# A change to a kernel

A Trainium2 kernel in raw Bass. Each change is traced through the code before it is run; then its result is given, and at the end why.

## The inputs

From the reference program:

~~~python
D_MODEL = 1024
BATCH = 1
SEQ = 256
DEPTH = 2
D_MIX = D_MODEL
CONV_CH = D_MIX // 2
SGU_CH = D_MIX - CONV_CH
CONV_GROUPS = 8
SGU_HEADS = 4
SGU_HEAD_DIM = SGU_CH // SGU_HEADS
CONV_WIDTH = 31
CHUNK = 128
D_IN = 2 * CONV_CH + 2 * SGU_CH
D_FF = 2816
N_EXPERTS = 8
TOP_K = 2
N_DENSE = (DEPTH + 1) // 2
N_MOE = DEPTH // 2
EPS = 1e-6
DEPTH_2 = 1
N_META = 16
BLOCK = 128
PAD = BLOCK - N_META
HEAD_DIM = 64
SB_HEADS = 8
SB_WIDTH = SB_HEADS * HEAD_DIM
SWA_Q_HEADS = 16
SWA_KV_HEADS = 2
SWA_GROUP = SWA_Q_HEADS // SWA_KV_HEADS
SWA_WIDTH = SWA_Q_HEADS * HEAD_DIM
SWA_KV_WIDTH = SWA_KV_HEADS * HEAD_DIM
WINDOW = 128
ROPE_THETA = 10000.0
RMS_EPS = 1e-6
SPLITS = (SB_WIDTH, SB_WIDTH, SB_WIDTH, SWA_WIDTH, SWA_KV_WIDTH, SWA_KV_WIDTH, SB_WIDTH, SWA_WIDTH, D_MODEL, D_MODEL)
IN_COLS = sum(SPLITS)
_drawn_inputs = setup_inputs
def setup_inputs(seed=0):
    out = dict(first_inputs(seed))
    for name, value in second_inputs(seed + 1).items():
        if name != "x":
            out[name + "_2"] = value
    return out
def setup_inputs(seed=0):
    import zlib
    import numpy as np
    out = dict(_drawn_inputs(seed))
    spreads = {}
    factors = {'conv_nb': 3.478,
     'sgu_nb': 3.863,
     'norm_gain_2': 7.977,
     'attn_sinks_2': 8.0,
     'final_norm_gain_2': 2.707}
    for name, (base, spread) in spreads.items():
        noise = np.random.default_rng([zlib.crc32(name.encode()), seed]).standard_normal(out[name].shape)
        drawn = base * np.exp(spread * noise) if base else spread * noise
        out[name] = __import__('jax').numpy.asarray(drawn.astype(out[name].dtype))
    for name, factor in factors.items():
        out[name] = (out[name] * factor).astype(out[name].dtype)
    return out
~~~

## The kernel

This version passes the check below. Parts that the changes do not touch are left out, as marked.

~~~python
import numpy as np
import concourse.bass as bass
from concourse import mybir
F32 = mybir.dt.float32
F32R = mybir.dt.float32r
BF16 = mybir.dt.bfloat16
I32 = mybir.dt.int32
ALU = mybir.AluOpType
ACT = mybir.ActivationFunctionType
AX = mybir.AxisListType
P = 128
T = 256
NB = T // P
D = 1024
KT = D // P
CC = 512
# ... lines 17 to 30 left out
RAWS, SPLITS = 4, 3
# ... lines 32 to 35 left out
TW = 352
QUADS, STEPS = 4, 8
STACK = T + 4 * (STEPS - 1)
STACK_COL = 16 + 2 * TAPS
WIDE = (384, 320)
# ... lines 41 to 50 left out
HD = 64
SBH, SWH, KVH = 8, 16, 2
SBW = SBH * HD
SWW = SWH * HD
# ... lines 55 to 76 left out
    before = (i[:, None] < i[None, :]).astype(float)
    e = np.arange(NE)
    earlier = np.tile((e[None, :] < e[:, None]).astype(float).reshape(1, -1), (P, 1))
# ... lines 80 to 87 left out
    half = HD // 2
# ... lines 89 to 101 left out
def model_program(nc, a, out):
# ... lines 103 to 139 left out
    yT_hi, yT_lo = xTm_hi[:, :, 0:T], xTm_lo[:, :, 0:T]
    gain = place("gain", [P, D], F32)
    small = place("small", [P, 2 * P], F32)
    ident, iota = small[:, 0:P], small[:, P:2 * P]
    eps = place("eps", [P, 1], F32)
    sumsq = place("sumsq", [P, NB], F32)
    first_sum = place("first_sum", [P, 8], F32)
    std = place("std", [P, NB], F32)
    rstd = place("rstd", [P, NB], F32)
# ... lines 149 to 157 left out
    xn = nc.alloc_sbuf_tensor_at("xn", [P, NB, D], F32, offset=R0)
# ... lines 159 to 178 left out
    cols = place("cols", [P, STACK_COL + 2 * QUADS * STEPS], F32, cur)
# ... lines 180 to 220 left out
    earlier = croute[:, P:P + NE * NE].rearrange("p (a b) -> p a b", a=NE)
# ... lines 222 to 252 left out
    z_sw = place("z_sw", [P, SWW // P, T], F32, spare)
# ... lines 254 to 280 left out
    rden = place("rden", [P, 8, 4], F32, cur)
# ... lines 282 to 298 left out
    ps = nc.alloc_psum_tensor("ps", [P, 8, 512], F32)
# ... lines 300 to 318 left out
    std_made, rstd_made, xn_made = sem("std_made"), sem("rstd_made"), sem("xn_made")
    xt_filled, xt_hi, xt_lo = sem("xt_filled"), sem("xt_hi"), sem("xt_lo")
    acc_ready, x_made = sem("acc_ready"), sem("x_made")
    def xn_count(n, b, half=1):
        if n == 6:
            return 24 + 2 * b + half + 1
        return (4 * n if n < 4 else 18) + 2 * b + half + 1
# ... lines 326 to 351 left out
    y_added, out_half = sem("y_added"), sem("out_half")
# ... lines 353 to 360 left out
    HC = CC // 2
# ... lines 362 to 411 left out
        before = 16 * MOE0 // RAWS if s < RAWS else 0
# ... lines 413 to 437 left out
    def make_high(act, c):
# ... lines 439 to 442 left out
        nc.scalar.activation(high[:, c % SPLITS, 0:n], raw[:, c % RAWS, 0:n], ACT.Copy).then_inc(hi_made, 1)
# ... lines 444 to 448 left out
    def keep_warm(bank, count):
        for _ in range(count):
            nc.tensor.transpose(ps[:, bank, 0:P], ident, ident)
    def three(out, xh, xl, wh, wl, first, last):
        nc.tensor.matmul(out, xh, wh, start=first, stop=False)
        nc.tensor.matmul(out, xh, wl, start=False, stop=False)
        return nc.tensor.matmul(out, xl, wh, start=False, stop=last)
    def half_by_half(hT, lT, tiles, s, acc_of, b, starts=False):
        wh, wl = (slot_view(r, s, len(tiles), D) for r in (high, low))
        for half in range(2):
            c = slice(half * 512, half * 512 + 512)
            for n, t in enumerate(tiles):
                mm = three(ps[:, acc_of(b, half), :], hT[:, t, b * P:b * P + P], lT[:, t, b * P:b * P + P], wh[:, n, c], wl[:, n, c],
                           starts, n == len(tiles) - 1)
            if half == 0:
                mm.then_inc(acc_ready, 1)
        return mm
    def row_product(hT, lT, tiles, s, acc_of, blocks, first, last, rings=None, done=None):
        hr, lr = rings or (high, low)
        wh, wl = (slot_view(r, s, len(tiles), D) for r in (hr, lr))
        def products(n, t, b):
            for half in range(2):
                c = slice(half * 512, half * 512 + 512)
                mm = three(ps[:, acc_of(b, half), :], hT[:, t, b * P:b * P + P], lT[:, t, b * P:b * P + P],
                           wh[:, n, c], wl[:, n, c], first and n == 0, last and n == len(tiles) - 1)
            return mm
        if done is not None:
            for b in range(blocks):
                for n, t in enumerate(tiles):
# ... lines 478 to 481 left out
        for n, t in enumerate(tiles):
# ... lines 483 to 489 left out
    NORMS = 7
# ... lines 491 to 505 left out
    y_ready, merged_made, x2_made, out_written = sem("y_ready"), sem("merged_made"), sem("x2_made"), sem("out_written")
# ... lines 507 to 521 left out
    SB_OUT = (6, 7, 2, 3)
    SW_OUT = (0, 1, 4, 5)
    def tile_of(c):
        return next(n for n, cs in enumerate(TILE_CHUNKS) if c in cs)
    def input_source(c):
# ... lines 527 to 529 left out
        rows = slice(0, 4 * P) if c == first else slice(4 * P, 8 * P)
# ... lines 531 to 533 left out
        w, n = ((a["w_branch_sb_2"], n) if n < BCH_SB else (a["w_branch_swa_2"], n - BCH_SB)
                if n < BCH_SB + BCH_SW else (a["w_out_2"], n - BCH_SB - BCH_SW))
        return w[0, 2 * n * P:(2 * n + 2) * P, :].rearrange("(t p) n -> p t n", p=P)
    def scores_bank(h):
        return 2 * (h % 2)
    def by_head(b):
        return qkv[:, b, 0:SWW].rearrange("p (t q) -> p t q", q=P)
    def keys_seen(b):
# ... lines 542 to 547 stand in the diff
                sp.wait_ge(w_used, chunk(n_items, 0) - 4)
                sp.dma_start(gain_b[:, :], a["norm_gain_2"][0:1, :].to_broadcast([P, D])).then_inc(gain_b_landed, 16)
            if c < RAWSB:
                sp.wait_ge(w_used, chunk(n_items, 0) - (7, 6, 6)[c])
            else:
                sp.wait_ge(blo_made, c - RAWSB + 1)
            src = input_source(c) if c < BCH_IN else branch_source(c)
            sp.dma_start(slot_view(rawb, c % RAWSB, src.shape[1], src.shape[2]), src).then_inc(wb_landed[c % RAWSB], 16)
# ... lines 556 to 562 stand in the diff
        pool.wait_ge(region_free, 1)
        pool.dma_start(csec[:, :], a["c_second"]).then_inc(second_landed, 16)
        pool.dma_start(masks[:, :], a["c_masks"]).then_inc(second_landed, 16)
        pool.dma_start(sinks[:, :], a["attn_sinks_2"][0:1, :].to_broadcast([P, SWH])).then_inc(second_landed, 16)
        pool.memset(sbkTm[:, :, :, :], 0.0).then_inc(sbkm_made, 1)
        pool.wait_ge(second_landed, 48)
        pool.tensor_copy(sbm[:, :], masks[:, 0:P]).then_inc(masks_made, 1)
        pool.tensor_copy(swm[:, :, :], masks[:, P:5 * P].rearrange("p (b n) -> p b n", b=NB)).then_inc(masks_made, 1)
        pool.tensor_copy(identb[:, :], ident).then_inc(masks_made, 1)
        pool.tensor_copy(sums[:, :], csec[:, 0:2 * P]).then_inc(masks_made, 1)
    def second_meta_keys(pool):
# ... lines 574 to 576 left out
        for r in range(2):
            rows = slice(64 * r, 64 * r + 64)
            pool.tensor_copy(sbkTm[rows, :, r, :], sbkT[rows, :, T:TM]).then_inc(sbkm_made, 1)
            pool.wait_ge(sbkm_made, r + 2)
    def second_scalar(act, n_items, prepare, norm_std, xt_high, finish):
        steps = [0]
        def step(ins):
            steps[0] += 1
            ins.then_inc(act_steps, 1)
            act.wait_ge(act_steps, steps[0])
        def high2(c):
# ... lines 588 to 592 left out
            nc.scalar.activation(highb[:, c % SPLITS, :], rawb[:, c % RAWSB, :], ACT.Copy).then_inc(bhi_made, 1)
        def read(n, b, func=ACT.Copy):
            pair = {ZB: lambda: z_sb[:, 2 * b:2 * b + 2, :], Z0: lambda: z_sw[:, 2 * b:2 * b + 2, :],
                    Z1: lambda: z_sw[:, 4 + 2 * b:6 + 2 * b, :], B0: lambda: gsig[:, 0, 2 * b:2 * b + 2, :],
# ... lines 597 to 609 left out
        def key_tile(t):
# ... lines 611 to 614 left out
            nc.scalar.activation(sbkT[:, t, :], ps[:, K_BANKS[t], 0:TM], ACT.Copy).then_inc(kt_made, 1)
        def query_tile(t):
# ... lines 617 to 620 left out
            nc.scalar.activation(sbqT[:, t, :], ps[:, Q_BANKS[t], 0:T], ACT.Copy, scale=HD ** -0.5).then_inc(qt_made, 1)
        def sb_log(p):
# ... lines 623 to 626 left out
            nc.scalar.activation(sb_x[:, u, :, :], sb_x[:, u, :, :], ACT.Exp, scale=-1.0)
            step(nc.scalar.activation(sb_xm[0:META, u, :], sb_xm[0:META, u, :], ACT.Exp, scale=-1.0))
            nc.scalar.activation(sb_x[:, u, :, :], sb_x[:, u, :, :], ACT.Ln, bias=one[:, 0:1]).then_inc(sb_log_made, 1)
            nc.scalar.activation(sb_xm[0:META, u, :], sb_xm[0:META, u, :], ACT.Ln, bias=one[0:META, 0:1]).then_inc(sb_log_made, 1)
        def m_high(p):
# ... lines 632 to 637 left out
            nc.scalar.activation(m_hi[:, :, :], sb_x[:, u, :, :], ACT.Copy).then_inc(m_hi_made, 1)
            nc.scalar.activation(mm_hi[:, :], sb_xm[:, u, :], ACT.Copy).then_inc(m_hi_made, 1)
# ... lines 640 to 644 left out
        def query_fill(n):
            act.wait_ge(qk_filled, n + 2)
            nc.scalar.activation(swqT[:, 2 * n:2 * n + 2, :], ps[:, 2 - n % 2, :].rearrange("p (t n) -> p t n", t=2), ACT.Copy,
                                 scale=HD ** -0.5).then_inc(qk_act, 1)
        def sw_exp(h):
# ... lines 650 to 653 left out
            for n in range(4):
                nc.scalar.activation(prob[:, u, n, keys], prob[:, u, n, keys], ACT.Exp,
                                     bias=nmax[:, u, n:n + 1], accum_out=den[:, u, n:n + 1]).then_inc(prob_made, 1)
            nc.scalar.activation(esink[:, u, :], esink[:, u, :], ACT.Exp).then_inc(prob_made, 1)
        def pt_first(h):
# ... lines 659 to 661 left out
            nc.scalar.activation(pt[:, 2 * (h % 2), :], ps[:, PT_BANK, :], ACT.Copy).then_inc(pt_act, 1)
        def sw_high(b):
            act.wait_ge(swz_made, b + 1)
            nc.scalar.activation(osT_hi[:, :, b * P:b * P + P], by_head(b), ACT.Copy).then_inc(ot_hi, 1)
        def sb_high():
            act.wait_ge(sbz_made, 1)
            nc.scalar.activation(sbT_hi[:, :, :], osb[:, :, :], ACT.Copy).then_inc(ot_hi, 1)
        def merged_high(j):
            act.wait_ge(merged_made, 4 + j + 1)
            nc.scalar.activation(yT_hi[:, 2 * j:2 * j + 2, :], merged[:, 2 * j:2 * j + 2, :], ACT.Copy).then_inc(xt_hi, 1)
        high2(0)
        act.wait_ge(w_used, chunk(n_items, 0) - 8)
        nc.scalar.activation(xTm_hi[:, :, T:TM], f(mT_hi[:, :, :]), ACT.Copy).then_inc(mt_split, 1)
        high2(1)
        finish(n_items, last=True)
        prepare(ACT.Sqrt)
        high2(2)
        for b in range(NB):
            junk, rows = ps[:, 4:6, :], lambda t: t[:, b, :].rearrange("p (h n) -> p h n", h=2)
            act.wait_ge(moe_added, 2 * b + 2)
            nc.scalar.activation(junk, rows(x), ACT.Square, accum_out=first_sum[:, b:b + 1]).then_inc(sumsq_made[b], 1)
            act.wait_ge(sumsq_made[b], 5)
            step(nc.scalar.activation(first_sum[:, 2 + b:3 + b], first_sum[:, b:b + 1], ACT.Identity, bias=first_sum[:, 6:7], scale=EPS / D))
            act.wait_ge(xn_made, GAINED + b + 1)
            nc.scalar.activation(junk, rows(xn), ACT.Square, accum_out=sumsq[:, b:b + 1]).then_inc(sumsq_made[b], 1)
            act.wait_ge(sumsq_made[b], 6)
            nc.scalar.activation(std[:, b:b + 1], sumsq[:, b:b + 1], ACT.Sqrt, bias=first_sum[:, 2 + b:3 + b], scale=1.0 / D).then_inc(std_made, 1)
        xt_high(4, 0, V_BANKS)
        xt_high(4, 1, V_BANKS)
        for b in range(NB):
            nc.scalar.activation(first_sum[:, 4 + b:5 + b], first_sum[:, b:b + 1], ACT.Sqrt, bias=eps[:, 0:1], scale=1.0 / D).then_inc(std_made, 1)
# ... lines 693 to 712 left out
        nc.scalar.activation(meta_v[0:META, SBW:], ps[0:META, FILL[0], 2 * KVW:4 * KVW], ACT.Copy).then_inc(mv_read, 1)
# ... lines 714 to 757 left out
        for b in range(NB):
            part = z_sw[:, :, b * P:b * P + P]
            nc.scalar.activation(part, part, ACT.Silu).then_inc(silu2_made, 1)
# ... lines 761 to 773 left out
        for c in range(27, 33):
            high2(c)
        merged_high(0)
        merged_high(1)
        high2(33)
        merged_high(2)
        merged_high(3)
        high2(34)
# ... lines 782 to 795 stand in the diff
                dve.wait_ge(w_used, chunk(n_items, 0) - (3, 2, 2)[c])
            dve.wait_ge(bhi_made, c + 1)
            nc.vector.tensor_tensor(lowb[:, c % SPLITS, :], rawb[:, c % RAWSB, :], f(highb[:, c % SPLITS, :]),
                                    ALU.subtract).then_inc(blo_made, 1)
        def rotate(rows, src, heads, n):
            half = HD // 2
            v3 = src.rearrange("p (h d) -> p h d", h=heads)
            tmp = rtmp[0:rows, 0:heads * HD].rearrange("p (h d) -> p h d", h=heads)
# ... lines 804 to 807 left out
            return nc.vector.tensor_tensor(v3, v3, tmp, ALU.add)
# ... lines 809 to 826 left out
        def sb_m(p):
            s, meta, u = SB_BANK[p % 2], SB_META[p % 2], p % 2
            dve.wait_ge(sb_log_made, 2 * p + 2)
            nc.vector.scalar_tensor_tensor(sb_x[:, u, :, :], ps[:, s:s + 2, 0:3 * P], 0.0, sb_x[:, u, :, :], ALU.max, ALU.add).then_inc(sb_m_made, 1)
            nc.vector.scalar_tensor_tensor(sb_xm[0:META, u, :], ps[0:META, meta, :], 0.0, sb_xm[0:META, u, :], ALU.max, ALU.add).then_inc(sb_m_made, 1)
# ... lines 832 to 847 left out
        def sw_max(h):
# ... lines 849 to 858 left out
            for n in range(4):
                scores = ps[:, s + n % 2, n // 2 * T + keys.start:n // 2 * T + T]
                nc.vector.tensor_tensor_reduce(out=prob[:, u, n, keys], in0=scores, in1=swm[:, b, keys], scale=1.0, scalar=NEG,
                                               op0=ALU.add, op1=ALU.max, accum_out=mx[:, u, n:n + 1]).then_inc(max_made, 1)
# ... lines 863 to 866 left out
        def sw_den(h):
            u = h % 2
            dve.wait_ge(prob_made, EXPS * (h + 1))
            step(nc.vector.tensor_tensor(rden[:, h, :], den[:, u, :], esink[:, u, :], ALU.add))
            nc.vector.reciprocal(rden[:, h, :], rden[:, h, :]).then_inc(den_made, 1)
            dve.wait_ge(den_made, h + 1)
            keys = keys_seen(half_step(h)[0])
            nc.vector.tensor_tensor(prob[:, u, :, keys], prob[:, u, :, keys],
                                    rden[:, h, :].rearrange("p (n o) -> p n o", o=1).to_broadcast([P, 4, T - keys.start]),
# ... lines 876 to 887 left out
        def sw_gate(b):
            dve.wait_ge(silu2_made, b + 1)
            dve.wait_ge(swo_made, 4 * b + 4)
            nc.vector.tensor_tensor(by_head(b), by_head(b), z_sw[:, :, b * P:b * P + P], ALU.mult).then_inc(swz_made, 1)
# ... lines 892 to 977 left out
        for j in range(4):
            dve.wait_ge(bw_used, BCH_IN + BCH_SB)
            dve.wait_ge(gsig_made, 1)
            part = slice(2 * j, 2 * j + 2)
            nc.vector.tensor_tensor(merged[:, part, :], ps[:, SB_OUT[j], :].rearrange("p (t n) -> p t n", t=2), gsig[:, 0, part, :],
# ... lines 983 to 985 left out
        def add_branch(j):
            part = slice(2 * j, 2 * j + 2)
            g2 = gsig[:, 1, part, :]
# ... lines 989 to 995 left out
            nc.vector.tensor_tensor(merged[:, part, :], merged[:, part, :], g2, ALU.add).then_inc(merged_made, 1)
        add_branch(0)
        merged_low(0)
        add_branch(1)
        merged_low(1)
        add_branch(2)
        low2(32)
        merged_low(2)
        add_branch(3)
# ... lines 1005 to 1022 stand in the diff
            return tuple(slot_view(r, c % SPLITS, rows, width) for r in (highb, lowb))
        def meta_values(c, bank, first, rows, width):
            pe.wait_ge(blo_made, c + 1)
            wh, wl = wide(c, rows, width)
            for k in range(rows):
                kt = 4 * (c % 2) + k if rows == 4 else k
                mm = three(ps[0:META, bank, first:first + width], xTm_hi[:, kt, T:TM], xTm_lo[:, kt, T:TM], wh[:, k, :], wl[:, k, :],
                           kt == 0, kt == KT - 1)
            return mm
        def meta_high(c):
            pe.wait_ge(bhi_made, c + 1)
            wh, _ = wide(c)
# ... lines 1035 to 1038 left out
        def meta_low(c):
            pe.wait_ge(blo_made, c + 1)
            _, wl = wide(c)
            for k in range(4):
                kt = 4 * c + k
                mm = nc.tensor.matmul(ps[0:META, 3, 0:W2], xTm_hi[:, kt, T:TM], wl[:, k, :], start=False, stop=kt == KT - 1)
            return mm
        def block(c, b, rows=4, width=W2):
            wh, wl = wide(c, rows, width)
            second_half = c == TILE_CHUNKS[tile_of(c)][-1]
            for k in range(rows):
                kt = 4 * second_half + k if rows == 4 else k
                mm = three(ps[:, FILL[b], 0:width], yT_hi[:, kt, b * P:b * P + P], yT_lo[:, kt, b * P:b * P + P],
                           wh[:, k, :], wl[:, k, :], kt == 0, kt == KT - 1)
            return mm
        def turned_block(c, b):
            wh, wl = wide(c)
            second_half = c == TILE_CHUNKS[tile_of(c)][-1]
            for k in range(4):
                kt = 4 * second_half + k
                for t in range(2):
                    o, chans = ps[:, FILL[b], t * T:t * T + T], slice((2 * b + t) * P, (2 * b + t) * P + P)
                    nc.tensor.matmul(o, wh[:, k, chans], yT_hi[:, kt, :], start=kt == 0 and t == 0, stop=False, **mmx)
                    nc.tensor.matmul(o, wh[:, k, chans], yT_lo[:, kt, :], start=False, stop=False, **mmx)
                    mm = nc.tensor.matmul(o, wl[:, k, chans], yT_hi[:, kt, :], start=False, stop=kt == KT - 1, **mmx)
# ... lines 1064 to 1081 left out
        def values():
            o = ps[:, FILL[0], 0:W2]
            for c in range(2):
                pe.wait_ge(xt_hi, 16 + c + 1)
                wh, _ = wide(c)
                for k in range(4):
                    nc.tensor.matmul(o, yT_hi[:, 4 * c + k, 0:P], wh[:, k, :], start=c == 0 and k == 0, stop=False)
            for c in range(2):
                pe.wait_ge(xt_lo, 16 + c + 1)
                wh, wl = wide(c)
                for k in range(4):
                    nc.tensor.matmul(o, yT_hi[:, 4 * c + k, 0:P], wl[:, k, :], start=False, stop=False)
                    mm = nc.tensor.matmul(o, yT_lo[:, 4 * c + k, 0:P], wh[:, k, :], start=False, stop=c == 1 and k == 3)
# ... lines 1095 to 1098 left out
        def columns(c, banks, width):
            pe.wait_ge(blo_made, c + 1)
            wh, wl = wide(c)
            for t in range(4):
                if not c % 2 and banks[t] in FILL:
                    pe.wait_ge(tile_read, FILL.index(banks[t]) + 1)
                for k in range(4):
                    kt = 4 * (c % 2) + k
                    o, cols = ps[:, banks[t], 0:width], slice(t * P, t * P + P)
                    nc.tensor.matmul(o, wh[:, k, cols], xTm_hi[:, kt, 0:width], start=kt == 0, stop=False)
                    nc.tensor.matmul(o, wh[:, k, cols], xTm_lo[:, kt, 0:width], start=False, stop=False)
                    mm = nc.tensor.matmul(o, wl[:, k, cols], xTm_hi[:, kt, 0:width], start=False, stop=kt == KT - 1)
# ... lines 1111 to 1224 left out
        def sw_output(h):
# ... lines 1226 to 1236 left out
            for kb in range(2):
                rows = slice(0, META if b == 0 and kb == 0 else P)
                for r in range(2):
                    cols = slice((2 * r + kb) * P, (2 * r + kb) * P + P)
# ... lines 1241 to 1243 left out
        def branch_chunk(c, tiles, hT, lT, banks, first, done=None):
            wh, wl = wide(c, 2, D)
            for m in range(KT):
                o, chans = ps[:, banks[m // 2], m % 2 * T:m % 2 * T + T], slice(m * P, m * P + P)
                for n, t in enumerate(tiles):
                    nc.tensor.matmul(o, wh[:, n, chans], hT[:, t, :], start=first and n == 0 and m % 2 == 0, stop=False, **mmx)
                    nc.tensor.matmul(o, wh[:, n, chans], lT[:, t, :], start=False, stop=False, **mmx)
                    mm = nc.tensor.matmul(o, wl[:, n, chans], hT[:, t, :], start=False, stop=False, **mmx)
# ... lines 1252 to 1313 left out
        for n in range(BCH_SB):
            c = BCH_IN + n
            pe.wait_ge(blo_made, c + 1)
            branch_chunk(c, (2 * n, 2 * n + 1), sbT_hi, sbT_lo, SB_OUT, n == 0).then_inc(bw_used, 1)
# ... lines 1318 to 1323 left out
        c0 = CHUNKS2 - BCH_OUT
        def out_products(c, n, b, half):
            wh, wl = wide(c, 2, D)
            t = 2 * (c - c0) + n
            cols = slice(half * 512, half * 512 + 512)
            return three(ps[:, SB_OUT[2 * b + half], :], yT_hi[:, t, b * P:b * P + P], yT_lo[:, t, b * P:b * P + P],
                         wh[:, n, cols], wl[:, n, cols], t == 0, t == KT - 1)
        pe.wait_ge(merged_made, 4)
        for c in (c0, c0 + 1):
            pe.wait_ge(blo_made, c + 1)
            pe.wait_ge(xt_lo, 20 + c - c0 + 1)
            for b in range(NB):
                for n in range(2):
                    for half in range(2):
                        mm = out_products(c, n, b, half)
            mm.then_inc(bw_used, 1)
        for c in (c0 + 2, c0 + 3):
            pe.wait_ge(blo_made, c + 1)
            pe.wait_ge(xt_lo, 20 + c - c0 + 1)
            for n in range(2):
# ... lines 1344 to 1353 stand in the diff
        return -(-(-(-TW * (q - 3) // P)) // 2)
    def dense_transposes(pe, j):
        for m in DENSE_AFTER.get(j, ()):
            pe.wait_ge(mult_made, 2 * (-(-(2 * m + 2) * P // TW)))
            if m >= 2:
                pe.wait_ge(ht_lo, m - 1)
            for kk in range(2):
                t = (2 * m + kk) % (4 * TW // P)
# ... lines 1362 to 1365 left out
    with nc.Block() as block:
        @block.sync
        def _(sp):
# ... lines 1369 to 1372 left out
            for l in range(2):
                for j in range(MIX_CHUNKS):
                    load(sp, c, mixer_source(l, j))
                    if c == 0:
                        sp.dma_start(xm[:, :], a["meta_tokens_2"]).then_inc(meta_landed, 16)
                        sp.dma_start(gain_m[:, :], a["norm_gain_2"][0:1, :].to_broadcast([META, D])).then_inc(meta_landed, 16)
                    c += 1
                if l == 0:
                    for j in range(FFN_CHUNKS):
                        load(sp, c, ffn_source(j))
                        c += 1
                        if 4 <= j < 4 + ITEMS:
                            zero = a["c_zero"][0:1, :].to_broadcast([CAP, D])
# ... lines 1386 to 1432 left out
        def _(pool):
            def load_gain(n, src):
                pool.wait_ge(xn_made, 4 * n if n < 5 else STREAM + NB)
                pool.dma_start(gain[:, :], src.to_broadcast([P, D])).then_inc(gain_landed[1], 16)
            def load_mix(l):
# ... lines 1438 to 1440 left out
                for n, name in enumerate(("conv_b", "conv_ng", "conv_nb")):
# ... lines 1442 to 1486 left out
            for r in range(2):
                for b in range(NB):
                    pool.indirect_dma_start(xs, bass.IndirectOffsetOnAxis(row_idx[:, r, b:b + 1], 0),
                                            xn[:, b, :], None).then_inc(xs_landed, 16)
# ... lines 1491 to 1495 left out
            for r, y in enumerate((y_first, y_second)):
                for b in range(NB):
                    n = NB * r + b
                    pool.wait_ge(w_used, chunk(last, Y_ISSUE[n]))
                    pool.tensor_tensor(turn[:, :], eps[:, :], eps[:, :], ALU.add).then_inc(pool_steps, 1)
# ... lines 1501 to 1506 left out
            pool.tensor_tensor(turn[:, :], eps[:, :], eps[:, :], ALU.add).then_inc(pool_steps, 1)
# ... lines 1508 to 1512 left out
        def _(act):
# ... lines 1514 to 1522 left out
            def norm_std(n, b):
                if b == 0 or n < 4:
# ... lines 1525 to 1528 left out
                    nc.scalar.activation(xn[:, b, :], x[:, b, :], ACT.Square, accum_out=sumsq[:, b:b + 1]).then_inc(sumsq_made[b], 1)
                act.wait_ge(sumsq_made[b], n + 1)
                nc.scalar.activation(std[:, b:b + 1], sumsq[:, b:b + 1], ACT.Sqrt, bias=eps[:, 0:1], scale=1.0 / D).then_inc(std_made, 1)
            def xt_high(tn, b, banks=(4, 5, 6, 7)):
                target = yT_hi if tn >= 4 else xT_hi
                for m in range(2):
                    act.wait_ge(xt_filled, 4 * tn + 2 * b + m + 1)
                    nc.scalar.activation(target[:, 4 * m:4 * m + 4, b * P:b * P + P],
                                         ps[:, banks[2 * b + m], :].rearrange("p (t n) -> p t n", t=4), ACT.Copy).then_inc(xt_hi, 1)
# ... lines 1538 to 1544 left out
            def mixer(l):
# ... lines 1546 to 1552 left out
                def centred_squares(m):
                    pair = slice(2 * m, 2 * m + 2)
                    act.wait_ge(yc_filled, 2 * l + 2 - m)
                    nc.scalar.activation(sq[:, pair, :], ps[:, CENTRED_BANKS[m], :].rearrange("p (t n) -> p t n", t=2),
                                         ACT.Square).then_inc(sq_made, 1)
                def group_std():
                    act.wait_ge(var_filled, l + 1)
                    act.wait_ge(rstd8_made, l)
                    nc.scalar.activation(std8[:, :], ps[0:8, VAR_BANK, 0:T], ACT.Sqrt, bias=eps[0:8, 0:1]).then_inc(std8_made, 1)
                def group_silu(m):
                    pair = slice(2 * m, 2 * m + 2)
                    act.wait_ge(yn_made, 2 * l + m + 1)
                    for t in (2 * m, 2 * m + 1):
                        nc.scalar.activation(sq[:, t, :], yT[:, t, :], ACT.Silu, scale=cols[:, 8 + t:9 + t],
                                             bias=cols[:, 12 + t:13 + t]).then_inc(cs_made, 1)
                    act.wait_ge(cs_made, 4 * l + 2 * m + 2)
                    nc.scalar.activation(xT_hi[:, pair, :], sq[:, pair, :], ACT.Copy).then_inc(cat_hi, 1)
# ... lines 1570 to 1575 left out
                if l == 0:
                    act.wait_ge(mt_filled, 1)
                    act.wait_ge(prep_made, 1)
                    nc.scalar.activation(mT_hi[:, :, :], ps[:, 6, T:T + KT * META].rearrange("p (t n) -> p t n", t=KT),
                                         ACT.Copy).then_inc(mt_split, 1)
# ... lines 1581 to 1590 left out
                nc.scalar.activation(vstd[:, :], vmv[:, :, 1], ACT.Sqrt, bias=eps[:, 0:1]).then_inc(vstd_made, 1)
                for n in range(NB * SH):
                    act.wait_ge(vnorm_ready, l + 1)
                    b, hh = n // SH, n % SH
                    part = v[:, b, hh * P:hh * P + P]
                    nc.scalar.activation(part, part, ACT.Identity, bias=vmv[:, n, 0:1], scale=vrstd[:, n:n + 1]).then_inc(vnorm_made, 1)
# ... lines 1597 to 1603 left out
                for n, t in enumerate(STACKED):
                    act.wait_ge(pe_conv, 2 * l + n + 1)
                    nc.scalar.activation(yT[:, t, :], ps[:, 6 + n, 0:T], ACT.Identity,
                                         bias=cols[:, 4 + t:5 + t]).then_inc(yT_made, 1)
# ... lines 1608 to 1612 left out
                for m in range(2):
                    act.wait_ge(gt_filled, 2 * l + m + 1)
                    nc.scalar.activation(xT_hi[:, 4 + 2 * m:6 + 2 * m, :], ps[:, TP[m], :].rearrange("p (t n) -> p t n", t=2),
                                         ACT.Copy).then_inc(cat_hi, 1)
                group_std()
                prepare(ACT.Silu)
                for m in (1, 0):
                    nc.scalar.activation(yT[:, 2 * m:2 * m + 2, :], ps[:, CENTRED_BANKS[m], :].rearrange("p (t n) -> p t n", t=2),
                                         ACT.Copy).then_inc(yT_made, 1)
# ... lines 1622 to 1635 left out
            for half in range(2):
                c = slice(half * 4 * HC, (half + 1) * 4 * HC)
                nc.scalar.activation(high[:, 0, c], raw[:, 0, c], ACT.Copy).then_inc(hi_made if half else first_high, 1)
            made[0] = 1
            act.wait_ge(meta_landed, 32)
            nc.scalar.activation(xm_junk[:, :], xm[:, :], ACT.Square, accum_out=meta_s[:, 0:1]).then_inc(meta_act, 1)
            act.wait_ge(meta_act, 1)
            nc.scalar.activation(meta_s[:, 1:2], meta_s[:, 0:1], ACT.Sqrt, bias=eps[0:META, 0:1], scale=1.0 / D).then_inc(meta_act, 1)
# ... lines 1644 to 1655 left out
            def dense_hidden_high(m):
                act.wait_ge(ht_filled, m + 1)
                nc.scalar.activation(hT_hi[:, 2 * m:2 * m + 2, :], ps[:, TP[m % 2], :].rearrange("p (t n) -> p t n", t=2),
                                     ACT.Copy).then_inc(ht_hi, 1)
# ... lines 1660 to 1669 left out
            nc.scalar.activation(router_hi[:, :, :], router[:, :, :], ACT.Copy).then_inc(route_hi, 1)
# ... lines 1671 to 1688 left out
            def finish(i, last=False):
                if last:
                    act.wait_ge(acc_ready, 7)
# ... lines 1692 to 1694 left out
                nc.scalar.activation(eo[:, 0:2, :], ps[:, 6, :].rearrange("p (t n) -> p t n", t=2), ACT.Copy).then_inc(eo_made, 1)
                if last:
                    act.wait_ge(w_used, chunk(i, 0))
                nc.scalar.activation(eo[:, 2, :], ps[:, 7, 0:DOWN_N], ACT.Copy).then_inc(eo_made, 1)
# ... lines 1699 to 1715 left out
        def _(dve):
# ... lines 1717 to 1722 left out
            def step(ins):
                steps[0] += 1
                ins.then_inc(dve_steps, 1)
                dve.wait_ge(dve_steps, steps[0])
            def norm_apply(n, target, b):
                dve.wait_ge(std_made, 2 * n + b + 1)
                nc.vector.reciprocal(rstd[:, b:b + 1], std[:, b:b + 1]).then_inc(rstd_made, 1)
                dve.wait_ge(rstd_made, 2 * n + b + 1)
                if n:
                    dve.wait_ge(gain_landed[1], 16 * (n - (n == 6)))
                for half in range(2):
                    c = slice(half * 512, half * 512 + 512)
                    if n == 0:
                        dve.wait_ge(gain_landed[0], 16 + half + 1)
                    factor = gain[:, c] if n else ps[:, GAIN_BANKS[half], :]
                    nc.vector.scalar_tensor_tensor(target[:, b, c], x[:, b, c], rstd[:, b:b + 1], factor, ALU.mult,
                                                   ALU.mult).then_inc(xn_made, 1)
            def gained(b):
                dve.wait_ge(gain_landed[1], 16 * 4)
                nc.vector.tensor_tensor(xn[:, b, :], x[:, b, :], gain[:, :], ALU.mult).then_inc(xn_made, 1)
            def apply_both(b):
                dve.wait_ge(std_made, 8 + b + 1)
                nc.vector.reciprocal(rstd[:, b:b + 1], std[:, b:b + 1]).then_inc(rstd_made, 1)
                dve.wait_ge(rstd_made, 8 + b + 1)
                dve.wait_ge(gain_b_landed, 16)
                dve.wait_ge(xn_made, GAINED + b + 1)
                for half in range(2):
                    c = slice(half * 512, half * 512 + 512)
                    nc.vector.scalar_tensor_tensor(xn[:, b, c], xn[:, b, c], rstd[:, b:b + 1], gain_b[:, c], ALU.mult,
                                                   ALU.mult).then_inc(xn_made, 1)
            def stream_norm(b):
                dve.wait_ge(std_made, 10 + b + 1)
                nc.vector.reciprocal(first_sum[:, 4 + b:5 + b], first_sum[:, 4 + b:5 + b]).then_inc(rstd_made, 1)
                dve.wait_ge(rstd_made, 10 + b + 1)
                nc.vector.scalar_tensor_tensor(x[:, b, :], x[:, b, :], first_sum[:, 4 + b:5 + b], gain[:, :], ALU.mult,
                                               ALU.mult).then_inc(xn_made, 1)
# ... lines 1759 to 1765 left out
            def add_output(n, b):
                for half in range(2):
                    part = x[:, b, half * 512:half * 512 + 512]
                    if b == 0 or half == 0:
                        dve.wait_ge(acc_ready, 2 * n + b + 1)
                    else:
                        dve.wait_ge(w_used, (MIX_CHUNKS, LAYER_CHUNKS, MOE0)[n])
                    nc.vector.tensor_tensor(part, part, ps[:, DOWN[2 * b + half], :], ALU.add).then_inc(x_made, 1)
# ... lines 1774 to 1788 left out
            def mixer(l):
# ... lines 1790 to 1809 left out
                def group_rstd():
                    dve.wait_ge(std8_made, l + 1)
                    dve.wait_ge(rb_filled, l)
                    nc.vector.reciprocal(rstd8[:, :], std8[:, :]).then_inc(rstd8_made, 1)
# ... lines 1814 to 1830 left out
                nc.vector.tensor_copy(cols[:, :], ps[:, 6, 0:STACK_COL + 2 * QUADS * STEPS]).then_inc(prep_made, 1)
# ... lines 1832 to 1869 left out
                for b in range(NB):
                    dve.wait_ge(vg_made, NB * l + b + 1)
                    nc.vector.tensor_tensor(v[:, b, :], v[:, b, :], sgu_o[:, :], ALU.add).then_inc(vn_made, 1)
                pair_taps(24, TAPS)
                for b in range(NB):
                    dve.wait_ge(sp_filled, 2 * l + b + 1)
                    dve.wait_ge(u_made, 2 * l + b + 1)
                    for hh in range(SH):
                        part = u[:, b, hh * P:hh * P + P]
# ... lines 1879 to 1898 left out
            nc.vector.memset(eps[:, :], EPS).then_inc(eps_made, 1)
# ... lines 1900 to 1913 left out
            for j in range(FFN_CHUNKS):
                low_upto(c0 + min(j + 2, FFN_CHUNKS))
                if j < 16 and j % 2 == 1:
                    q = j // 2
                    for b in range(NB):
                        dve.wait_ge(w_used, MIX_CHUNKS + 2 * q + 2)
                        dve.wait_ge(silu_made, 2 * q + b + 1)
                        part = h[:, b, (q % 4) * TW:(q % 4) * TW + TW]
                        nc.vector.tensor_tensor(part, part, ps[:, 2 + b, 0:TW], ALU.mult).then_inc(mult_made, 1)
# ... lines 1923 to 1955 left out
            def add_rows(n):
# ... lines 1957 to 1960 left out
                nc.vector.scalar_tensor_tensor(x[:, b, :], (y_first, y_second)[r][:, b, :], row_gate[:, r, b:b + 1], x[:, b, :],
                                               ALU.mult, ALU.add).then_inc(y_added, 1)
            def hidden(i, piece):
                first, tiles = piece * PIECE_TILES[0], PIECE_TILES[piece]
                for t in range(TOKS):
# ... lines 1966 to 1970 left out
                    part = eh[piece][:, t, 0:WIDE[piece]]
                    nc.vector.tensor_tensor(part, part, ps[:, n, 0:WIDE[piece]], ALU.mult).then_inc(emult_made, 1)
# ... lines 1973 to 2072 left out
            def add_last_item():
                dve.wait_ge(y_added, 2 * NB)
                for b in range(NB):
                    dve.wait_ge(last_filled, b + 1)
                    for half in range(2):
                        part = x[:, b, half * 512:half * 512 + 512].rearrange("p (s n) -> p s n", s=2)
                        first = LAST_BANKS[b][2 * half]
                        nc.vector.scalar_tensor_tensor(part, ps[:, first:first + 2, 0:DOWN_N], row_gate[:, 1, b:b + 1], part,
                                                       ALU.mult, ALU.add).then_inc(moe_added, 1)
# ... lines 2082 to 2085 left out
        def _(pe):
            def norm_transposes(n, tn, b, banks=(4, 5, 6, 7)):
                for m in range(2):
                    pe.wait_ge(xn_made, xn_count(n, b, m))
# ... lines 2090 to 2101 left out
            def mixer(l):
                c0 = LAYER_CHUNKS * l
                def turned(j):
                    c = c0 + j
                    pe.wait_ge(lo_made, c + 1)
                    wh, wl = (slot_view(r, c % SPLITS, KT, HC) for r in (high, low))
# ... lines 2108 to 2116 left out
                def turned_in_passes():
                    wh, wl = (slot_view(r, c0 % SPLITS, KT, HC) for r in (high, low))
# ... lines 2119 to 2137 left out
                    one_pass(wl, xT_hi, range(KT), False, True).then_inc(w_used, 1)
                def by_token(j):
                    c, kh = c0 + j, j % 2
                    pe.wait_ge(lo_made, c + 1)
                    wh, wl = (slot_view(r, c % SPLITS, 4, CC) for r in (high, low))
# ... lines 2143 to 2198 left out
                def out_chunk(n):
# ... lines 2200 to 2218 left out
                    row_product(xT_hi, xT_lo, (k, k + 1), c % SPLITS, lambda b, half: DOWN[2 * b + half], 1,
                                False, True).then_inc(acc_ready, 1)
# ... lines 2221 to 2278 left out
            for j in range(16):
# ... lines 2280 to 2285 left out
                wh, wl = (slot_view(r, c % SPLITS, KT, TW) for r in (high, low))
# ... lines 2287 to 2333 left out
            for b in range(NB):
                for d in (6, 7):
# ... lines 2336 to 2340 left out
                    wh, wl = (slot_view(r, c % SPLITS, len(down_tiles(d)), D) for r in (high, low))
# ... lines 2342 to 2348 left out
                if b == 0:
                    mm.then_inc(acc_ready, 1)
# ... lines 2351 to 2423 left out
            def item(i, last=False):
# ... lines 2425 to 2434 left out
                for j in range(16, FFN_CHUNKS):
# ... lines 2436 to 2449 left out
                    if last and j == FFN_CHUNKS - 1:
                        for t in range(TOKS):
                            for n, tile in enumerate(DOWN_TILES[j - 16]):
                                mm = down(j, first, t, n, tile)
                            if t:
                                mm.then_inc(w_used if t == TOKS - 1 else acc_ready, 1)
# ... lines 2456 to 2513 left out
~~~

## The check

Each version is built for the chip and then run in the instruction-level simulator with its race detector on. The run must end, and the outputs must be finite and agree with the reference within bounds. A version can fail by a data race, a semaphore race, a deadlock, NaN or inf, wrong values, a read of memory that it has not written, or a refusal by the build. The simulator fills memory that was never written with NaN and refuses most reads of bytes that still belong to an earlier tile. The race detector takes semaphore waits and drains, with what follows from them, as order. Queue order serves between TensorE's matmuls and transposes, except in the row-tile case below; on another engine it does not order a compute instruction's write after an earlier compute instruction's read, whatever the distance. It also counts as data races, when nothing orders them, two engines on one PSUM bank and 32-partition quadrant, reads included; two matmuls from different row tiles of one tiling mode into one bank and quadrant; and two Pool instructions in which different Q7 cores both read or both write the same 16 partitions, the cores being counted from each operand's start partition. A wait on an engine's compute instruction covers its earlier compute instructions. Most reads of SBUF or PSUM bytes last written under another tensor's name are refused, padding included.

## Change 1, to the kernel above

~~~diff
--- before.py
+++ after.py
@@ -542,6 +542,8 @@
         return slice(P - META if b == 0 else 0, T)
     def half_step(h):
         return h // 4, h // 2 % 2, h % 2
+    LAST_PARTS = (slice(0, 512), slice(512, 768), slice(768, 1024))
+    ADDED, GAINED_LAST = (3, 4, 6), 7
     def second_loads(sp, n_items):
         for c in range(CHUNKS2):
             if c == RAWSB:
@@ -556,7 +558,10 @@
         for b in range(NB):
             for half in range(2):
                 c = slice(half * 512, half * 512 + 512)
-                sp.wait_ge(xn_made, xn_count(NORMS - 1, b, half))
+                if b and half:
+                    sp.wait_ge(x2_made, GAINED_LAST + 1)
+                else:
+                    sp.wait_ge(xn_made, xn_count(NORMS - 1, b, half))
                 sp.dma_start(out[0, b * P:b * P + P, c], xn[:, b, c]).then_inc(out_written, 16)
         sp.wait_ge(out_written, 64)
     def second_small_loads(pool):
@@ -782,14 +787,19 @@
         prepare(ACT.Sqrt)
         act.wait_ge(x2_made, 2)
         norm_std(6, 0)
-        part = rden[:, 0, 0:2]
-        for half in range(2):
-            act.wait_ge(x2_made, 3 + half)
-            step(nc.scalar.activation(xn[:, 1, half * 512:half * 512 + 512], x[:, 1, half * 512:half * 512 + 512], ACT.Square,
-                                      accum_out=part[:, half:half + 1]))
-            if half == 0:
-                step(nc.scalar.activation(sumsq[:, 1:2], part[:, 0:1], ACT.Identity, bias=eps[:, 0:1], scale=1.0 / D))
-        nc.scalar.activation(std[:, 1:2], part[:, 1:2], ACT.Sqrt, bias=sumsq[:, 1:2], scale=1.0 / D).then_inc(std_made, 1)
+        part = rden[:, 0, 0:len(LAST_PARTS)]
+        sums_of = rden[:, 1, 0:len(LAST_PARTS)]
+        for n, c in enumerate(LAST_PARTS):
+            act.wait_ge(x2_made, ADDED[n])
+            step(nc.scalar.activation(xn[:, 1, c], x[:, 1, c], ACT.Square, accum_out=part[:, n:n + 1]))
+            if n < len(LAST_PARTS) - 1:
+                step(nc.scalar.activation(sums_of[:, n:n + 1], part[:, n:n + 1], ACT.Identity,
+                                          bias=sums_of[:, n - 1:n] if n else eps[:, 0:1], scale=1.0 / D))
+        last = len(LAST_PARTS) - 1
+        nc.scalar.activation(std[:, 1:2], part[:, last:last + 1], ACT.Sqrt, bias=sums_of[:, last - 1:last], scale=1.0 / D).then_inc(std_made, 1)
+        act.wait_ge(rstd_made, 2 * NORMS)
+        act.wait_ge(x2_made, GAINED_LAST)
+        nc.scalar.activation(xn[:, 1, D // 2:], z_sw[:, 0:2, :].rearrange("p t n -> p (t n)"), ACT.Copy, scale=rstd[:, 1:2]).then_inc(x2_made, 1)
     def second_vector(dve, n_items, step, norm_apply, apply_both, stream_norm, xt_low, add_last_item):
         def low2(c):
             if c < SPLITS:
@@ -1005,18 +1015,24 @@
         merged_low(3)
         low2(33)
         low2(34)
-        def add_last(b):
-            for half in range(2):
-                part = x[:, b, half * 512:half * 512 + 512]
-                if b == 0:
-                    dve.wait_ge(acc_ready, 8)
-                else:
-                    dve.wait_ge(out_half, half + 1)
-                nc.vector.tensor_tensor(part, part, ps[:, SB_OUT[2 * b + half], :], ALU.add).then_inc(x2_made, 1)
-        add_last(0)
+        for half in range(2):
+            part = x[:, 0, half * 512:half * 512 + 512]
+            dve.wait_ge(acc_ready, 8)
+            nc.vector.tensor_tensor(part, part, ps[:, SB_OUT[half], :], ALU.add).then_inc(x2_made, 1)
         norm_apply(6, xn, 0)
-        add_last(1)
-        norm_apply(6, xn, 1)
+        x_gained = z_sw[:, 0:2, :].rearrange("p t n -> p (t n)")
+        for n, c in enumerate(LAST_PARTS):
+            dve.wait_ge(out_half, n + 1)
+            half = c.start // 512
+            bank = slice(c.start - 512 * half, c.stop - 512 * half)
+            nc.vector.tensor_tensor(x[:, 1, c], x[:, 1, c], ps[:, SB_OUT[2 + half], bank], ALU.add).then_inc(x2_made, 1)
+            if half:
+                dve.wait_ge(x2_made, ADDED[n])
+                nc.vector.tensor_tensor(x_gained[:, bank], x[:, 1, c], gain[:, c], ALU.mult).then_inc(x2_made, 1)
+        dve.wait_ge(std_made, 2 * NORMS)
+        nc.vector.reciprocal(rstd[:, 1:2], std[:, 1:2]).then_inc(rstd_made, 1)
+        dve.wait_ge(rstd_made, 2 * NORMS)
+        nc.vector.scalar_tensor_tensor(xn[:, 1, 0:512], x[:, 1, 0:512], rstd[:, 1:2], gain[:, 0:512], ALU.mult, ALU.mult).then_inc(xn_made, 1)
     def second_tensor(pe, n_items, norm_transposes, last_item):
         mmx = dict(skip_group_check=True)
         def wide(c, rows=4, width=W2):
@@ -1344,10 +1360,14 @@
                 for half in range(2):
                     mm = out_products(c, n, 0, half)
         mm.then_inc(acc_ready, 1)
-        for half in range(2):
+        for cols in LAST_PARTS:
+            half = cols.start // 512
+            o = ps[:, SB_OUT[2 + half], cols.start - 512 * half:cols.stop - 512 * half]
             for c in (c0 + 2, c0 + 3):
+                wh, wl = wide(c, 2, D)
                 for n in range(2):
-                    mm = out_products(c, n, 1, half)
+                    t = 2 * (c - c0) + n
+                    mm = three(o, yT_hi[:, t, P:T], yT_lo[:, t, P:T], wh[:, n, cols], wl[:, n, cols], False, t == KT - 1 and cols.stop in (512, D))
             mm.then_inc(out_half, 1)
     DENSE_AFTER = {2: (0,), 4: (1,), 6: (2, 3), 8: (4,), 10: (5,), 12: (6, 7), 14: (8,), 16: (9, 10)}
     def dense_free(q):
~~~

### Trace

1. The diff, hunk by hunk.
 - Hunk 1 adds `LAST_PARTS` (columns 0:512, 512:768, 768:1024), `ADDED = (3, 4, 6)` and `GAINED_LAST = 7`.
 - Hunk 2: the fourth output DMA on `sp` waits `x2_made` >= 8 instead of `xn_made`.
 - Hunk 3, ScalarE: squares of block 1 in three parts, with `part = rden[:, 0, 0:3]` and `sums_of = rden[:, 1, 0:3]`; then a scaled Copy from `z_sw[:, 0:2, :]` into `xn[:, 1, 512:]`.
 - Hunk 4, VectorE: three adds from `SB_OUT` banks, two products into `z_sw`, a reciprocal, and one normalised half.
 - Hunk 5, TensorE: block 1's last products run per part, with `out_half` raised three times instead of twice.

2. Does `x2_made` count as its constants say? Block 0's two adds bring it to 1 and 2. In the loop, n=0 has half=0 and its add makes 3. For n=1 the add makes 4, VectorE waits `ADDED[1]`=4, and the product makes 5. For n=2 the add makes 6, VectorE waits 6, and the product makes 7. ScalarE waits 3, 4 and 6 before its squares, then 7, and its Copy makes 8. The `sp` wait is `GAINED_LAST + 1` = 8. ScalarE's single increment comes after it has seen 7, so no other increment can stand in for it. The numbers agree.

3. Can the cross-engine waits form a cycle? ScalarE raises `std_made` to 14 after its third square, which needs `x2_made` 6. VectorE waits `std_made` >= 14 only after issuing the product that makes 7. It then raises `rstd_made` to 14 (13 came from `norm_apply(6, xn, 0)`), and ScalarE waits 14 for it. TensorE waits on none of these. The chain runs in one direction, so nothing hangs. For the third DMA, `xn_count(6, 1, 0)` = 24+2+0+1 = 27, and the single new `xn_made` increment after block 0's 25 and 26 gives 27.

4. Is the sum of squares right? For n=0, `sums_of[0]` = part[0]/D + eps. For n=1, the bias is `sums_of[:, 0:1]`, giving part[1]/D added to it. For n=2 no Identity runs, and `std` takes part[2]/D with bias `sums_of[:, 1:2]`. Each read follows a `step`, which waits on `act_steps`. The value is the mean square plus eps, as before.

5. Is `rden` free for the wider use? Its earlier writer and reader is VectorE's `sw_den`. ScalarE reaches the new code only after `x2_made`, which VectorE raises much later, so those uses are ordered before it. The bytes keep the name `rden`, and every new column is written before it is read. Whether another tensor overlies row 1 is decided in lines left out.

6. Is `z_sw` written too early? The last printed reader is `sw_gate(b)` on VectorE, which raises `swz_made`. Queue order does not cover a write after a read, so a semaphore path is needed. ScalarE's `sw_high` waits `swz_made` and raises `ot_hi`; its later instruction `merged_high` feeds `yT_hi`. VectorE's own `add_branch` and ScalarE's work lead to TensorE's products and then to `out_half`. The wait lines joining these pieces are partly left out, but the data dependence runs that way. The view `p t n -> p (t n)` of 2 by 256 is 512 contiguous floats; `bank` is 0:256 and then 256:512, and both halves are written before ScalarE's wait for 7. Overlays of `z_sw` lie in lines left out.

7. Are the new operands legal? The Copy takes `scale=rstd[:, 1:2]`, a [P, 1] pointer; the Trainium skill's ScalarE page states that an ACTIVATE's scale may be an immediate or a per-partition pointer. The input and output are SBUF float32 of 512 elements. VectorE's products read two SBUF tensors that start at partition 0. Its adds read one PSUM operand and one SBUF operand. Legality holds there.

8. Does the accumulation still add up? For c in `c0 + 2, c0 + 3`, t runs 4 to 7, and the start flag is False. Block 1's t = 0 to 3 were accumulated over full 512-column halves in the earlier loop, where `t == 0` gave the start. The bits of banks 2 and 3 are therefore set in every column, and each narrower piece adds. Columns 512:768 get no stop flag; on the chip, `last_mm` has no effect. Whether the builder objects to a read before stop is not shown.

9. Which banks do the three parts use? `SB_OUT = (6, 7, 2, 3)` and `o = ps[:, SB_OUT[2 + half], ...]`.
 - Part 0: half=0, bank 2, columns 0:512.
 - Part 1: half=1, bank 3, columns 0:256.
 - Part 2: half=1, bank 3, columns 256:512.

 The old loop gave each half its own bank, so a read of one ran beside writes of the other. Now two parts share bank 3.

10. What separates VectorE's read of part 1 from TensorE's writes of part 2? TensorE's lines per part are four calls of `three`, twelve matmuls, then `mm.then_inc(out_half, 1)`. No `pe.wait_ge` stands inside the `for cols in LAST_PARTS` loop. After the increment to 2, the twelve matmuls of part 2 follow at once into bank 3, all 128 partitions. VectorE meanwhile passes `dve.wait_ge(out_half, n + 1)` with n=1, that is 2, and runs `nc.vector.tensor_tensor(x[:, 1, c], x[:, 1, c], ps[:, SB_OUT[2 + half], bank], ALU.add)`, reading bank 3, columns 0:256, all four quadrants.

 Does any wait order them? VectorE does not wait for 3 until n=2, after this read. TensorE never waits on `x2_made` here. Disjoint columns do not help: the Trainium skill's PSUM page says that a TensorE write against a VectorE read in one bank and quadrant collides even at disjoint columns, and that the hardware neither arbitrates nor stalls. The pair is unordered on every schedule.

11. Do parts 0 and 2 add another such pair? VectorE reads bank 2 for part 0 while TensorE writes bank 3, so that is clean. The part 2 read follows `out_half` 3, after TensorE's last matmul. Only the part 1 read is exposed.

12. Weighing. The counts, the arithmetic, the third and fourth DMA waits and the operands close on printed lines. The missing stop flag and the overlays of `z_sw` remain unseen risks and do not lead. The unordered access to bank 3, VectorE's read of columns 0:256 against TensorE's writes of 256:512, depends on no left-out line and on no schedule. The forecast is that the race detector reports a PSUM bank conflict between these two engines.

Verdict before the run: it fails with a data race (chance of passing: 4 in 100).

### Result

The version failed with a data race.

~~~text
PsumBankConflict: PSUM bank conflict (core 0): DVE READ(ps) and the earlier PE WRITE(ps) both use PSUM bank 3, partitions 0-31, and nothing orders them: the earlier instruction is PE instruction #9248 and engine DVE is only synchronized with PE instructions through #9236.
Prior Instruction I-14608 :  PE Matmult out=[dt.float32@ps_set+1792:[[4096, 128], [1, 256]]] in=[dt.float32r@highb_53_set+3840:[[6144, 128], [1, 256]], dt.float32r@xTm_lo_68_set+2032:[[2176, 128], [1, 128]]] start_tensor_calc=False stop_tensor_calc=True tile_size=(128, 128) tile_position=(0, 0)  update:S[out_half]++1
Current Instruction I-3882 : DVE TensorTensor wait:S[out_half]>=2 out=[dt.float32@x_60_set+1536:[[2048, 128], [1, 256]]] in=[dt.float32@x_60_set+1536:[[2048, 128], [1, 256]], dt.float32@ps_set+1536:[[4096, 128], [1, 256]]] op=AluOpType.add  update:S[x2_made]++1
~~~

## Trying a fix

Step 10 found this: PE #9248, twelve after the covered #9236, is part 2's last write at `ps_set+1792`; DVE reads part 1 at `ps_set+1536`, both in bank 3. Part 2 needs its own bank from `t == 0`; `SW_OUT[0]`, likely drained by `add_branch(0)`, keeps the overlap that a wait would remove.

~~~diff
--- before.py
+++ after.py
@@ -544,4 +544,5 @@
         return h // 4, h // 2 % 2, h % 2
     LAST_PARTS = (slice(0, 512), slice(512, 768), slice(768, 1024))
+    PART_BANKS = (SB_OUT[2], SB_OUT[3], SW_OUT[0])
     ADDED, GAINED_LAST = (3, 4, 6), 7
     def second_loads(sp, n_items):
@@ -1026,5 +1027,5 @@
             half = c.start // 512
             bank = slice(c.start - 512 * half, c.stop - 512 * half)
-            nc.vector.tensor_tensor(x[:, 1, c], x[:, 1, c], ps[:, SB_OUT[2 + half], bank], ALU.add).then_inc(x2_made, 1)
+            nc.vector.tensor_tensor(x[:, 1, c], x[:, 1, c], ps[:, PART_BANKS[n], 0:c.stop - c.start], ALU.add).then_inc(x2_made, 1)
             if half:
                 dve.wait_ge(x2_made, ADDED[n])
@@ -1345,12 +1346,19 @@
             return three(ps[:, SB_OUT[2 * b + half], :], yT_hi[:, t, b * P:b * P + P], yT_lo[:, t, b * P:b * P + P],
                          wh[:, n, cols], wl[:, n, cols], t == 0, t == KT - 1)
+        def last_products(c, n, part):
+            wh, wl = wide(c, 2, D)
+            t, cols = 2 * (c - c0) + n, LAST_PARTS[part]
+            o = ps[:, PART_BANKS[part], 0:cols.stop - cols.start]
+            return three(o, yT_hi[:, t, P:T], yT_lo[:, t, P:T], wh[:, n, cols], wl[:, n, cols], t == 0, t == KT - 1)
         pe.wait_ge(merged_made, 4)
         for c in (c0, c0 + 1):
             pe.wait_ge(blo_made, c + 1)
             pe.wait_ge(xt_lo, 20 + c - c0 + 1)
-            for b in range(NB):
-                for n in range(2):
-                    for half in range(2):
-                        mm = out_products(c, n, b, half)
+            for n in range(2):
+                for half in range(2):
+                    out_products(c, n, 0, half)
+            for n in range(2):
+                for part in range(len(LAST_PARTS)):
+                    mm = last_products(c, n, part)
             mm.then_inc(bw_used, 1)
         for c in (c0 + 2, c0 + 3):
@@ -1361,12 +1369,8 @@
                     mm = out_products(c, n, 0, half)
         mm.then_inc(acc_ready, 1)
-        for cols in LAST_PARTS:
-            half = cols.start // 512
-            o = ps[:, SB_OUT[2 + half], cols.start - 512 * half:cols.stop - 512 * half]
+        for part in range(len(LAST_PARTS)):
             for c in (c0 + 2, c0 + 3):
-                wh, wl = wide(c, 2, D)
                 for n in range(2):
-                    t = 2 * (c - c0) + n
-                    mm = three(o, yT_hi[:, t, P:T], yT_lo[:, t, P:T], wh[:, n, cols], wl[:, n, cols], False, t == KT - 1 and cols.stop in (512, D))
+                    mm = last_products(c, n, part)
             mm.then_inc(out_half, 1)
     DENSE_AFTER = {2: (0,), 4: (1,), 6: (2, 3), 8: (4,), 10: (5,), 12: (6, 7), 14: (8,), 16: (9, 10)}
~~~

Parts 0, 1 and 2 now use banks 2, 3 and 0, each opened at `t == 0` and closed at `t == KT - 1`, so the reads of parts 0 and 1 find TensorE in another bank, and the read of part 2 follows TensorE's last matmul. Bank 0 is first rewritten after `xt_lo` reaches 21, which `merged_low(0)` likely raises after `add_branch(0)`. All semaphore counts stay. The unprinted uses of bank 0 and overlays of `z_sw` are the remaining risks, and they weigh little. Chance of passing: 86 in 100.

The patched version passed the check.

The pass confirms that with banks 2, 3 and 0 no read of a part meets an unordered write; the patched version was not run on a chip. It cures the fault without added waits and keeps all three parts. It gives up one more PSUM bank and, for `c0` and `c0 + 1`, twelve extra, narrower matmuls. That `add_branch(0)` drains bank 0 was a guess at left-out lines, which the pass supports.

## Why change 1 failed

The deciding rule is on the Trainium skill's PSUM page and in the check's text: two engines may not be unordered on one bank and quadrant, even at disjoint columns. Before the change each half of block 1 had its own bank, so one could be read while the other was written.

On a chip. The risk is there where the two accesses overlap in time: that page reports `PSUM_COLLISION` and says that colliding readers mostly get wrong data. Not run there.

The trace in hindsight. The forecast was right, and steps 9 and 10 decided it.

Steps 5 and 6 rested partly on left-out lines, for overlays and for the waits before `z_sw` is rewritten. The patched version keeps both uses unchanged, `rden` with three columns per row, and passed, so the simulator accepts them. Step 8's missing stop flag on columns 512:768 did not stop the build. Whether the simulator would object to the read was not seen, since the race came first and the patched version closes every part at `t == KT - 1`.

To carry over. When an accumulation is split into finer column parts so that another engine can start on one early, map each part to its PSUM bank, and check that the read of a part is ordered against every write of another part into the same bank and quadrant, or give the parts different banks.
